# A change to a kernel

A Trainium2 kernel in raw Bass. Each change is traced through the code before it is run; then its result is given, and at the end why.

## The inputs

From the reference program:

~~~python
D_MODEL = 1024
BATCH = 1
SEQ = 256
DEPTH = 2
N_A = DEPTH // 2
N_B = DEPTH - N_A
LRU_WIDTH = D_MODEL
LRU_HEADS = 8
LRU_BLOCK = LRU_WIDTH // LRU_HEADS
LRU_CONV = 4
LRU_C = 8.0
N_HEADS = 8
HEAD_DIM = D_MODEL // N_HEADS
Q_BLOCK = 128
D_FF = 3 * D_MODEL
FFN_CONV = 3
DN_ALPHA = (2 * DEPTH) ** 0.25
DN_BETA = (8 * DEPTH) ** -0.25
LN_EPS = 1e-5
GRID_W = 64
CTX_LEN = 256
A_GROUPS = 4
A_GROUP_DIM = 128
A_WIDTH = A_GROUPS * A_GROUP_DIM
B_WIDTH = 512
CONV_WIDTH = 31
CONV_PAD = (CONV_WIDTH - 1) // 2
AB_IN = A_WIDTH + 2 * B_WIDTH
AB_MIX = A_WIDTH + B_WIDTH
C_HEADS = 4
C_KV_HEADS = 2
C_GROUP = C_HEADS // C_KV_HEADS
C_HEAD_DIM = 128
C_WIDTH = C_HEADS * C_HEAD_DIM
C_KV_WIDTH = C_KV_HEADS * C_HEAD_DIM
D_HEADS = 4
D_NOPE = 128
D_ROPE = 64
D_V = 128
Q_LORA = 384
KV_LORA = 256
D_WIDTH = D_HEADS * D_V
CD_IN = C_WIDTH + 2 * C_KV_WIDTH + Q_LORA + KV_LORA + D_ROPE
CD_MIX = C_WIDTH + D_WIDTH
ROPE_THETA = 10000.0
N_GROUPS = 4
EXPERTS_PER_GROUP = 8
TOP_K = 2
def setup_inputs(seed=0):
    out = dict(first_inputs(seed))
    for name, value in second_inputs(seed + 1).items():
        if name != "x":
            out[name + "_2"] = value
    return out
def setup_inputs(seed=0):
    import zlib
    import numpy as np
    out = dict(_drawn_inputs(seed))
    spreads = {}
    factors = {'lru_b_in': 3.617,
     'lru_conv_b': 4.266,
     'lru_b_gates': 8.0,
     'lru_b_out': 6.014,
     'ffn_conv_b': 6.565,
     'ctx_2': 3.014,
     'norm_mix_g_2': 3.889,
     'conv_b_2': 7.22,
     'conv_norm_g_2': 5.1,
     'q_norm_g_2': 8.0,
     'k_norm_g_2': 8.0,
     'cq_norm_g_2': 8.0,
     'ckv_norm_g_2': 8.0,
     'router_grp_b_2': 8.0,
     'router_exp_b_2': 5.64}
    for name, (base, spread) in spreads.items():
        noise = np.random.default_rng([zlib.crc32(name.encode()), seed]).standard_normal(out[name].shape)
        drawn = base * np.exp(spread * noise) if base else spread * noise
        out[name] = __import__('jax').numpy.asarray(drawn.astype(out[name].dtype))
    for name, factor in factors.items():
        out[name] = (out[name] * factor).astype(out[name].dtype)
    return out
~~~

## The kernel

This version passes the check below. Parts that the changes do not touch are left out, as marked.

~~~python
from contextlib import ExitStack
import numpy as np
import concourse.bass as bass
from concourse import mybir
ALU = mybir.AluOpType
ACT = mybir.ActivationFunctionType
AX = mybir.AxisListType
F32 = mybir.dt.float32
BF16 = mybir.dt.bfloat16
I32 = mybir.dt.int32
ds = bass.ds
P = 128
D = 1024
KT = D // P
S = 256
# ... lines 16 to 23 left out
MSLOTS = 6
ALPHA = (2 * 2) ** 0.25
LN_EPS = 1e-5
RMS_EPS = 1e-6
NMOD = 6
NE = 32
NG = 4
EFF = 512
B = 64
NTOK = [2 * S, S]
NBLK = [2 * (((2 * n + NE * B) // B + 1) // 2) for n in NTOK]
# ... lines 35 to 37 left out
VEC = {}
_at = 0
for _name, _cols in [
# ... lines 41 to 44 left out
    ("ckv_g", 2), ("final_g", 8),
]:
    VEC[_name] = _at
    _at += _cols
NVEC = _at
TAB = {}
_at = 0
# ... lines 52 to 58 stand in the diff
NTAB = _at
def tables():
    t = np.zeros((P, NTAB), np.float32)
    p = np.arange(P)
    put = lambda name, a: t.__setitem__((slice(0, a.shape[0]), slice(TAB[name], TAB[name] + a.shape[1])), a)
    put("ident", np.eye(P))
    put("suffix", (p[:, None] >= p[None, :]).astype(np.float64))
# ... lines 66 to 76 left out
    for name, dim in (("c", 128), ("d", 64)):
        nf = dim // 4
        inv = (np.float32(10000.0) ** (-np.arange(nf, dtype=np.float32) / np.float32(nf))).astype(np.float32)
        a = np.concatenate([inv[:, None] * row[None], inv[:, None] * col[None]], 0).astype(np.float64)
        cos, sin = np.repeat(np.cos(a), 2, 0), np.repeat(np.sin(a), 2, 0)
        sin[0::2] *= -1
        put("cos_" + name, cos)
# ... lines 84 to 90 stand in the diff
    def __init__(self, eng, sem):
        self.eng, self.sem, self.n, self.turn, self.per, self.start = eng, sem, 0, None, 0, 0
    def mark(self, ins):
        self.n += 1
        ins.then_inc(self.sem, 1)
        return self.n
    def wait(self, n):
        if self.turn is None:
            self.eng.wait_ge(self.sem, n)
        else:
            self.eng.wait_ge(self.sem, self.turn * self.per + n)
    def __call__(self, ins):
        self.wait(self.mark(ins))
    def loop(self, turn, per):
        self.turn, self.per, self.start = turn, per, self.n
    def end_loop(self, turns=None):
        assert self.n - self.start == self.per, (self.n - self.start, self.per)
        self.turn = None
        if turns is not None:
            self.n = self.start + self.per * turns
def build(nc, a, upto=99):
    ctx = ExitStack()
    with ctx:
        def sb(name, shape, dt=F32):
            return ctx.enter_context(nc.sbuf_tensor(name, shape, dt))
# ... lines 116 to 119 left out
        ring = sb("ring", [P, MSLOTS, KT * CH])
        X = sb("X", [P, KT, N2])
        H = sb("H", [P, KT, N2])
        S1 = sb("S1", [P, KT, N2])
        S2 = sb("S2", [P, KT, N2])
        S3 = sb("S3", [P, KT, N2])
        vec = sb("vec", [P, NVEC])
        tab = sb("tab", [P, NTAB])
        std = sb("std", [P, 2, N2])
        modv = sb("modv", [P, 2, 48, 2])
        gsv = sb("gsv", [P, 4, KT, 2])
        cs = sb("cs", [P, 16])
        sp = sb("sp", [P, 8, 8])
        rw = sb("rw", [P, 2, KT, 36])
        rb = sb("rb", [1, 2, 36])
# ... lines 135 to 143 stand in the diff
            return tab[0:rows, TAB[name] + off:TAB[name] + off + n]
        def vc(name, i=0, n=1):
            return vec[:, VEC[name] + i:VEC[name] + i + n]
        ident, ones = tabv("ident", P), tabv("ones", P)
        def flat(t):
            return t[:, :, :].rearrange("p a n -> p (a n)")
        def part(t, off, *dims):
            n = int(np.prod(dims))
            v = flat(t)[:, off:off + n]
            if len(dims) == 2:
                return v.rearrange("p (a b) -> p a b", a=dims[0])
            if len(dims) == 3:
# ... lines 156 to 164 stand in the diff
        slot_of, nth, prev, _users = [], [], [], {}
        def add(name, sources, slots):
            c0[name] = len(chunks)
            for src, s_ in zip(sources, slots, strict=True):
                c = len(chunks)
# ... lines 170 to 195 left out
            return ring[:, s, 0:k * n].rearrange("p (k n) -> p k n", k=k)
        w_landed = sems("w_landed", SLOTS)
        full, free = sems("bank_full", 4), sems("bank_free", 4)
        u0, n_units = {}, 0
# ... lines 200 to 206 stand in the diff
            n_units += n
        def bank(u, n=2 * S):
            return T[:, u % 4, 0:n]
        def pair(u):
            return T[:, u % 4, :].rearrange("p (a n) -> p a n", a=2)
        def take(pe, u):
            if u >= 4:
                pe.wait_ge(free[u % 4], u // 4)
        def got(eng, u):
            eng.wait_ge(full[u % 4], u // 4 + 1)
        def read(eng, u):
            eng.wait_ge(free[u % 4], u // 4 + 1)
# ... lines 219 to 247 left out
        ln_std, ln_nrm, x_ready = sem("ln_std"), sem("ln_nrm"), sem("x_ready")
# ... lines 249 to 252 left out
        gs_ready = sem("gs_ready")
        n_sq, n_ms, n_std, n_nrm, h_ready = sem("n_sq"), sem("n_ms"), sem("n_std"), sem("n_nrm"), sem("h_ready")
        cv_ready, cv_used = sem("cv_ready"), sem("cv_used")
        yc_ready, yn_ready, yb_ready = sem("yc_ready"), sem("yn_ready"), sem("yb_ready")
# ... lines 257 to 264 stand in the diff
        so_m, so_n = sem("so_m"), sem("so_n")
        block = ctx.enter_context(nc.Block())
        N_CONST, N_LATE = 2, 5
        att_order, att_u = pipelined(NH, u0["att"])
        so_order, so_u = pipelined(16, u0["soft"])
        def turns(eng, l):
            n = [eng.value_load(plan[0:1, j, 0:1], min_val=1, max_val=NBLK[j] // 2) for j in range(l + 1)]
            return (0, n[0]) if l == 0 else (n[0], n[0] + n[1])
        def turn_of_layer(i, t0, l):
            return i if l == 0 else nc.s_assert_within(i - t0, 0, NBLK[l] // 2 - 1, skip_runtime_bounds_check_because=
                                                       "the loop runs from t0 over at most that many turns")
        ybr, xp, xbr, gi, gr, av = (part(S1, 0, 8, S), part(S1, 2048, 8, S), part(S2, 0, 8, S),
                                    part(S2, 2048, 8, S), part(S3, 0, 8, S), part(S3, 2048, 8, S))
        m2, uu, hs = part(H, 0, 8, S), part(H, 2048, 8, S), part(S1, 2048, 8, S)
        hy, lo = part(S3, 0, 8, S), part(S2, 2048, 8, S)
        lns, lxc, lsq = part(H, 0, 8, S), part(S3, 2048, 8, S), part(S3, 0, 8, S)
        hab, gT = part(S1, 0, 2, 2, S), part(S1, 1024, 2, S)
        macc = part(S1, 1536, 2, 2, CH)
        kT, vv, qT, oT = part(S1, 0, 8, S), part(S1, 2048, 2, D), part(S2, 0, 8, S), part(S2, 2048, 8, S)
        zs, ze, zl, zw = part(S3, 0, 2, 512), part(S3, 1024, 2, 512), part(S3, 2048, 2, 512), part(S3, 3072, 2, 512)
# ... lines 285 to 292 stand in the diff
        kn, vD = part(S3, 0, 4, 512), part(S3, 2048, 4, 512)
        rtmp = part(H, 0, 4, 512)
        pp, pt, oo = part(H, 0, 2, 512), part(H, 1024, 2, 512), part(H, 2048, 8, S)
        def kt8(t, k, n=S):
            return t[:, k, 0:n]
        TT = [NTOK[l] // P for l in range(2)]
        nsq0 = [0, 4, 6, 10, 14, 18]
        ACT_F = ACT.Identity
        @block.sync
        def _(sp_):
            def released(c, i=0):
                for l in range(2):
                    j = c - c0[f"ffn{l}"]
                    if 0 <= j < 5 * NJ:
                        t = j // 5
                        if j % 5 < 2:
                            sp_.wait_ge(f_full, i * 8 + (24 * l + 4 * t + 4))
                        elif j % 5 < 4:
                            sp_.wait_ge(mod_acc_ready, i * 4 + (2 * NJ * l + 2 * t + j % 5 - 1))
                        else:
                            sp_.wait_ge(g_used, i * 8 + (24 * l + 4 * t + 6))
                        return
                u = last_unit[c]
                sp_.wait_ge(full[u % 4], u // 4 + 1)
            def static(c):
# ... lines 318 to 321 left out
                sp_.dma_start(slot(c, k, n), src).then_inc(w_landed[slot_of[c]], 16)
            def ffn(l):
                base = c0[f"ffn{l}"]
# ... lines 325 to 328 left out
                def load(i, p, j, peeled=False):
# ... lines 330 to 337 left out
                    sp_.dma_start(slot(c, src.shape[1], src.shape[2]), src).then_inc(w_landed[slot_of[c]], 16)
# ... lines 339 to 349 left out
            def moe(l):
# ... lines 351 to 353 left out
                def load(m, w):
                    src = w.rearrange("e (k p) n -> p (e k) n", p=P)
                    sp_.dma_start(mslot(m, src.shape[1], src.shape[2]), src).then_inc(r["landed"][m], 16)
                for j in range(3):
                    load(j, weights[j][l][0:1])
                sp_.wait_ge(r["planned"], l + 1)
                t0, t1 = turns(sp_, l)
                def expert(i, at, s):
                    e = sp_.value_load(plan[0:1, l, ds(at * 2 + (1 + s), 1)], min_val=0, max_val=NE - 1)
                    for j, w in enumerate(weights):
                        if j < 2:
                            sp_.wait_ge(r["m_full"], 2 * i + (s + 1))
# ... lines 366 to 373 stand in the diff
                    for s in range(2):
                        expert(i, at, s)
                if l == 0:
                    sp_.wait_ge(r["y_full"], t1 * 2 + 2)
                    for t in range(TT[0]):
                        sp_.wait_ge(r["cg"][t], 32)
# ... lines 380 to 391 left out
            sp_.wait_ge(s_out, 16)
        @block.tensor
        def _(pe):
            def landed(c):
                pe.wait_ge(w_landed[slot_of[c]], 16 * nth[c])
            def dense(c, n_tiles, rhs, u, width, k_tiles=KT, n=CH, m0=0):
                w = slot(c, k_tiles, n)
                per = 512 // width
                for m in range(n_tiles):
# ... lines 401 to 406 left out
                    if m % per == per - 1 or m == n_tiles - 1:
                        ins.then_inc(full[(u + m // per) % 4], 1)
# ... lines 409 to 421 left out
            def ffn(l):
                base = c0[f"ffn{l}"]
# ... lines 424 to 429 left out
                with pe.Fori(0, NJ // 2) as i:
                  for p in range(2):
                    ca, cb, cd = (base + 5 * p + j for j in (0, 1, 4))
# ... lines 433 to 447 left out
                    pe.wait_ge(w_landed[slot_of[cb]], i * 16 + 16 * nth[cb])
# ... lines 449 to 475 left out
            def route(l):
                tt = TT[l]
                for t in range(tt):
                    for hf in range(2):
# ... lines 480 to 484 left out
                        ins.then_inc(full[u % 4], 1)
# ... lines 486 to 493 left out
                ins.then_inc(full[u % 4], 1)
                pe.wait_ge(r["m_ready"], l + 1)
# ... lines 496 to 502 left out
                ins.then_inc(full[u % 4], 1)
                u += 1
                take(pe, u)
                for t in range(tt):
                    ins = pe.matmul(bank(u)[:, 0:NE], ones, m_[:, t, :], start=(t == 0), stop=(t == tt - 1))
                ins.then_inc(full[u % 4], 1)
            def experts(l):
                pe.wait_ge(r["planned"], l + 1)
                t0, t1 = turns(pe, l)
                if l == 0:
                    pe.sem_inc(r["m_full"], 2)
# ... lines 514 to 524 stand in the diff
                        pe.wait_ge(r["landed"][3 * s], 16 * i + 16)
                        pe.wait_ge(r["landed"][3 * s + 1], 16 * i + 16)
                        pe.wait_ge(r["xT"], i + (l + 2))
                        for k in range(KT):
                            for c in range(2):
                                ins = pe.matmul(T[c * B:(c + 1) * B, s, :].rearrange("p (a n) -> p a n", a=2),
                                                xgT[:, k, s * B:(s + 1) * B],
                                                ring[:, 3 * s:3 * s + 2, k * CH + c * 256:k * CH + (c + 1) * 256],
                                                start=(k == 0), stop=(k == KT - 1))
                        ins.then_inc(r["m_full"], 1)
                        if s == 1:
                            turn_tokens(i + 1)
                        pe.wait_ge(r["hm"], 2 * i + (s + 1))
                        for j in range(2):
                            ins = pe.transpose(T[:, 2, j * P:(j + 1) * P], hm[:, s, j * P:(j + 1) * P], ident)
                        ins.then_inc(r["hT_full"], 1)
                        pe.wait_ge(r["landed"][3 * s + 2], 16 * i + 16)
                        pe.wait_ge(r["m_act"], 2 * i + (s + 1))
                        pe.wait_ge(r["hT"], 2 * i + (s + 1))
# ... lines 544 to 549 left out
                        ins.then_inc(r["y_full"], 1)
            def combine(l):
                tt = TT[l]
                pe.wait_ge(r["cb"], 4 + 2 * l)
                per = 4 // tt
                for k in range(KT):
# ... lines 556 to 562 left out
                    if k % per == per - 1:
                        ins.then_inc(full[u % 4], 1)
# ... lines 565 to 570 left out
            for h in range(8):
# ... lines 572 to 577 left out
                ins.then_inc(full[u % 4], 1)
# ... lines 579 to 587 left out
            if upto >= 2:
# ... lines 589 to 592 left out
                for j in range(2):
                    c = c0["kv"] + 2 + j
                    landed(c)
                    for t in range(2):
# ... lines 597 to 601 left out
                        ins.then_inc(full[u % 4], 1)
# ... lines 603 to 607 left out
                for what, h in att_order:
# ... lines 609 to 626 left out
                    ins.then_inc(full[u % 4], 1)
# ... lines 628 to 636 left out
            if upto >= 4:
# ... lines 638 to 645 left out
                for g in range(4):
                    for st in range(2):
# ... lines 648 to 652 left out
                        ins.then_inc(full[u % 4], 1)
                for g in range(4):
# ... lines 655 to 663 left out
                    ins.then_inc(full[u % 4], 1)
# ... lines 665 to 677 left out
            if upto >= 6:
# ... lines 679 to 685 left out
                for t in range(4):
# ... lines 687 to 691 left out
                    if t % 2 == 1:
                        ins.then_inc(full[(u + 4 + t // 2) % 4], 1)
# ... lines 694 to 696 left out
                landed(c + 3)
                dense(c + 3, 1, lambda k: H[:, k, :], u + 9, N2, n=192)
                take(pe, u + 10)
                for k in range(KT):
                    ins = pe.matmul(bank(u + 10)[0:64, :], slot(c + 3, KT, 192)[:, k, P:192], H[:, k, :],
# ... lines 702 to 727 stand in the diff
                wq = slot(c, 3, 768)
                for h in range(4):
                    if h % 2 == 0:
                        take(pe, u + h // 2)
                    for k in range(3):
                        ins = pe.matmul(pair(u + h // 2)[:, h % 2, :], wq[:, k, h * 192:h * 192 + P], cq[:, k, :],
                                        start=(k == 0), stop=(k == 2))
                    if h % 2 == 1:
                        ins.then_inc(full[(u + h // 2) % 4], 1)
                for h in range(4):
# ... lines 738 to 742 left out
                    if h % 2 == 1:
                        ins.then_inc(full[(u + 2 + h // 2) % 4], 1)
                u, c = u0["ukv"], c0["ukv"]
                landed(c)
                pe.wait_ge(cd_n, 2)
                wk = slot(c, 2, D)
                for h in range(4):
# ... lines 750 to 753 left out
                    ins.then_inc(full[(u + h) % 4], 1)
                for t in range(4):
                    take(pe, u + 4 + t)
                    for k in range(2):
                        ins = pe.matmul(bank(u + 4 + t).rearrange("p (h d) -> p h d", h=4),
                                        ckv[:, k, t * P:(t + 1) * P],
# ... lines 760 to 765 stand in the diff
                    take(pe, u + j)
                    rhs = part(S2, 2560 + 512 * j, 512)[0:64, :] if j < 2 else kr[0:64, 0:S]
                    pe.matmul(bank(u + j, 512 if j < 2 else S)[0:64, :], tabv("swap", 64, rows=64), rhs,
                              start=True, stop=True).then_inc(full[(u + j) % 4], 1)
                pe.wait_ge(cd_rot, 2)
                read(pe, u0["ukv"] + 7)
                for what, n in so_order:
# ... lines 773 to 793 left out
                    ins.then_inc(full[u % 4], 1)
# ... lines 795 to 807 left out
        def _(act):
            own = Chain(act, act_own)
            A = nc.scalar.activation
            def layer_norm(i):
                for j in range(4):
                    if j == 0:
                        act.wait_ge(ln_xc, i + 1)
                    A(lsq[:, 2 * j:2 * j + 2, :], lxc[:, 2 * j:2 * j + 2, :], ACT.Square).then_inc(ln_sq, 1)
                act.wait_ge(ln_var, i + 1)
                A(std[:, 0, 0:S], T[:, 7, 0:S], ACT.Sqrt, scale=1.0 / D, bias=LN_EPS).then_inc(ln_std, 1)
                for k in range(KT):
                    act.wait_ge(ln_nrm, 8 * i + k + 1)
                    A(x1[:, k, :], lns[:, k, :], ACT_F, bias=vc("ln_b", 8 * i + k)).then_inc(x_ready, 1)
            def ffn(l):
                with act.Fori(0, NJ // 2) as i:
                    for t, m in ((t, t % 4) for t in range(8)):
                        for h in range(2):
                            cw = 3 * 48 * l + 2 * 48 + 24 * h + t
                            cb = 48 * l + 24 * h + t
# ... lines 827 to 829 left out
                            A(hab[:, m % 2, h, :], T[:, m % 2, h * S:(h + 1) * S], ACT_F,
                              scale=vec[:, ds(i * 8 + (VEC["ffn_conv_w"] + cw), 1)],
                              bias=vec[:, ds(i * 8 + (VEC["ffn_conv_b"] + cb), 1)]).then_inc(f_id, 1)
                        act.wait_ge(f_conv, i * 8 + (24 * l + t + 3))
                        A(hab[:, m % 2, 0, :], hab[:, m % 2, 0, :], ACT.Gelu_apprx_tanh).then_inc(f_gelu, 1)
            def norm(r, src, k_tiles=KT, n=N2, sq=S1, off=0, wait=None, shift=None):
                for j in range(k_tiles // 2):
                    if wait is not None:
                        wait(2 * j + 1)
                    A(sq[:, off + 2 * j:off + 2 * j + 2, 0:n], src[:, 2 * j:2 * j + 2, 0:n],
                      ACT.Square).then_inc(n_sq, 1)
                act.wait_ge(n_ms, r + 1)
                A(std[:, 0, 0:n], T[:, 7, 0:n], ACT.Sqrt, scale=1.0 / (k_tiles * P), bias=RMS_EPS).then_inc(n_std, 1)
                if shift is not None:
                    l, w, q = shift
                    streams = n // S
                    for k in range(KT):
                        act.wait_ge(n_nrm, 8 * q + k + 1)
                        for v in range(streams):
                            ins = A(H[:, k, v * S:(v + 1) * S], H[:, k, v * S:(v + 1) * S], ACT_F,
                                    bias=modv[:, l, 24 * w + k, v:v + 1])
                        ins.then_inc(h_ready, 1)
            def evac(u, out, n=512, rows=P, in_=None, scale=1.0, func=ACT_F, bias=0.0):
                got(act, u)
                A(out, bank(u, n)[0:rows, :] if in_ is None else in_, func, scale=scale, bias=bias)\
                    .then_inc(free[u % 4], 1)
            def route(l):
                tt = TT[l]
# ... lines 858 to 860 left out
                act.wait_ge(r["ge"], l + 1)
                A(rt[:, 512:512 + 5 * tt], rt[:, 512:512 + 5 * tt], ACT.Exp).then_inc(r["gx"], 1)
            def experts(l):
                nc.scalar.preload_act_table(ACT.Silu)
                act.wait_ge(r["planned"], l + 1)
                t0, t1 = turns(act, l)
                if l == 0:
# ... lines 868 to 873 stand in the diff
                        act.wait_ge(r["m_full"], 2 * i + (s + 3))
                        A(sg[:, s, :], T[:, s, 0:256], ACT.Silu).then_inc(r["sg"], 1)
                        act.wait_ge(r["y_st"][s], 32 * i + 32)
                        act.wait_ge(r["y_full"], 2 * i + (s + 3))
                        A(yb[:, s, :], T[:, 4 + s, :], ACT.Copy).then_inc(r["m_act"], 1)
                        act.wait_ge(r["m_act"], 2 * i + (s + 3))
                        for n in range(2):
                            act.dma_start(y_rows[ds(at * (2 * B) + s * B, B), n * 512:(n + 1) * 512],
                                          yb[n * B:(n + 1) * B, s, :]).then_inc(r["y_st"][s], 16)
                for s in range(2):
                    act.wait_ge(r["y_st"][s], t1 * 32 + 32)
                act.sem_inc(r["y_all"], 1)
            act.dma_start(x1, a["xT"].rearrange("(k p) n -> p k n", p=P)).then_inc(s_const, 16)
# ... lines 887 to 890 left out
            A(sp[:, 1, :], sp[:, 0, :], ACT.Exp, scale=-1.0).then_inc(s_sp, 1)
            act.wait_ge(s_const, 16 * N_CONST)
            A(cs[:, :], vc("c", 0, 16), ACT.Sigmoid).then_inc(s_cs, 1)
# ... lines 894 to 910 left out
            for k in range(8):
                A(av[:, k, :], gr[:, k, :], ACT.Exp, scale=sp[:, 6, k:k + 1])
                A(m2[:, k, :], gr[:, k, :], ACT.Exp, scale=sp[:, 7, k:k + 1]).then_inc(a_ready, 1)
            act.wait_ge(m2_ready, 1)
            A(m2[:, :, :], m2[:, :, :], ACT.Sqrt).then_inc(mult_ready, 1)
# ... lines 916 to 925 left out
            if upto >= 2:
# ... lines 927 to 931 left out
                for h in range(NH + 2):
                    if h < NH:
# ... lines 934 to 939 left out
                        A(ze[:, h % 2, :], ze[:, h % 2, :], ACT.Ln, bias=1.0).then_inc(at_ln, 1)
                    if 1 <= h <= NH:
                        act.wait_ge(at_e, h)
                        A(zw[:, (h - 1) % 2, :], zw[:, (h - 1) % 2, :], ACT.Exp).then_inc(at_w0, 1)
# ... lines 944 to 949 left out
            if upto >= 4:
# ... lines 951 to 956 left out
                def conv_products(taps):
                    for t in taps:
                        out = S3[:, 4 + t % 4, :] if t else S3[:, 3, :]
                        if t >= 5:
                            act.wait_ge(cv_used, t - 4)
                        A(out.rearrange("p (a n) -> p a n", a=2), U[:, 3, :, t:t + S], ACT_F, scale=vc("conv_w", 4 * t + 3),
                          bias=vc("conv_b", 3) if t == 0 else 0.0).then_inc(cv_ready, 1)
# ... lines 964 to 975 left out
                norm(1, S3, 4, sq=S1, off=4, wait=lambda k: act.wait_ge(yc_ready, 2))
                for m in range(4):
                    act.wait_ge(yn_ready, m + 1)
                    A(S3[:, m, :], S3[:, m, :], ACT.Silu).then_inc(yb_ready, 1)
                norm(2, X, sq=S2, wait=lambda k: read(act, u0["out_ab"] + k), shift=(0, 1, 1))
# ... lines 981 to 983 left out
            if upto >= 6:
                norm(3, X, sq=S2, wait=lambda k: read(act, u0["comb0"] + k), shift=(1, 0, 2))
                u = u0["in_cd"]
                for j in range(2):
                    evac(u + j, part(S1, 512 * j, 512))
                for j in range(2):
                    evac(u + 2 + j, qk[:, 2 + j, :])
                for j in range(2):
                    evac(u + 4 + j, part(S1, 2048 + 512 * j, 512))
                evac(u + 6, part(S1, 3072, 512))
                evac(u + 7, part(S1, 3584, 256), n=256)
# ... lines 995 to 1010 stand in the diff
                for j in range(2):
                    evac(u + 2 + j, part(S2, 2560 + 512 * j, 512)[0:64, :], rows=64)
                u = u0["ukv"]
                for j in range(4):
                    evac(u + j, kn[:, j, :])
                for j in range(4):
                    evac(u + 4 + j, vD[:, j, :])
                for n in range(16 + 2):
                    if n < 16:
                        h = n // 2
                        scale = float(P) ** -0.5 if h < 4 else 192.0 ** -0.5
# ... lines 1022 to 1025 left out
                        A(pp[:, n % 2, :], bank(so_u["a", n]), ACT.Exp, scale=scale, bias=rt[:, 2 * n:2 * n + 1],
                          accum_out=rt[:, 64 + 2 * n:65 + 2 * n]).then_inc(free[so_u["a", n] % 4], 1)
# ... lines 1028 to 1030 left out
                norm(4, X, n=S, wait=lambda k: read(act, u0["out_cd"] + k // 2), shift=(1, 1, 3))
            if upto >= 7:
                route(1)
                experts(1)
                norm(5, X, n=S, sq=S2, wait=lambda k: read(act, u0["comb1"] + k // 2))
        @block.vector
        def _(dve):
            own = Chain(dve, dve_own)
            V = nc.vector
            STT = V.scalar_tensor_tensor
# ... lines 1041 to 1058 left out
            def ffn(l):
                base = c0[f"ffn{l}"]
                if l == 0:
                    dve.sem_inc(f_conv, 2)
                    dve.sem_inc(g_ready, 2)
                    dve.sem_inc(mod_out, 1)
# ... lines 1065 to 1131 left out
            def route(l):
                tt = TT[l]
                for t in range(tt):
                    u = u0[f"rows{l}"] + 2 * t + 1
                    got(dve, u)
                    V.tensor_copy(hrow[:, t, 512:1024], bank(u)).then_inc(free[u % 4], 1)
# ... lines 1138 to 1140 left out
                ge, gap = v3(512, 4), v3(512 + 4 * tt, 1)
# ... lines 1142 to 1145 left out
                iota = lambda w: tab[:, TAB["iota"]:TAB["iota"] + w].unsqueeze(1).to_broadcast([P, tt, w])
# ... lines 1147 to 1169 left out
                V.tensor_tensor(M, oh1, oh2, ALU.add).then_inc(r["m_ready"], 1)
                V.tensor_tensor(gap, m2_, m1, ALU.subtract).then_inc(r["ge"], 1)
                dve.wait_ge(r["gx"], l + 1)
# ... lines 1173 to 1180 left out
                V.tensor_copy(cnt, bank(u + 1, NE)).then_inc(free[(u + 1) % 4], 1)
# ... lines 1182 to 1191 left out
                V.tensor_tensor(tmp, bank(u, n).rearrange("p (t e) -> p t e", t=tt),
                                st.unsqueeze(1).to_broadcast([P, tt, NE]), ALU.add).then_inc(free[u % 4], 1)
# ... lines 1194 to 1196 left out
                own(V.tensor_reduce(gm, oh1, AX.X, ALU.add))
                own(V.tensor_reduce(gi_, oh2, AX.X, ALU.add))
                own(V.tensor_copy(dst[:, 0:tt, 0:1], gm))
                V.tensor_copy(dst[:, 0:tt, 1:2], gi_).then_inc(r["dest"], 1)
                nb_ = NBLK[l]
# ... lines 1202 to 1208 stand in the diff
                own(V.tensor_scalar(fl[:, 1:nb_ + 1], fl[:, 1:nb_ + 1], float(NE - 1), None, ALU.min))
                own(V.tensor_scalar(cmp_[:, 0, 0:nb_ // 2], io[:, 0:nb_ // 2], 2.0, ends[0:1, NE - 1:NE], ALU.mult,
                                    ALU.is_lt))
                own(V.tensor_reduce(fl[:, 0:1], cmp_[:, 0, 0:nb_ // 2], AX.X, ALU.add))
                V.tensor_copy(plan[0:1, l, 0:nb_ + 1], fl).then_inc(r["planned"], 1)
            def tmp_th(nth):
                return rt[:, 384:384 + NE * nth].rearrange("p (e j) -> p e j", e=NE)
            def experts(l):
                dve.wait_ge(r["planned"], l + 1)
# ... lines 1218 to 1234 stand in the diff
                w1, w2 = v3(740), v3(744)
                g0, g1 = part(S1, 0, 4, D), part(S2, 0, 4, D)
                for t in range(tt):
                    dve.wait_ge(r["cg"][t], 32 * (l + 1))
                    own(V.tensor_scalar(g0[:, t, :], g0[:, t, :], w1[:, t:t + 1], None, ALU.mult))
                    STT(out=g0[:, t, :], in0=g1[:, t, :], scalar=w2[:, t:t + 1], in1=g0[:, t, :],
                        op0=ALU.mult, op1=ALU.add).then_inc(r["cb"], 1)
# ... lines 1242 to 1268 left out
            V.tensor_tensor(cs[:, :], cs[:, :], vc("c", 0, 16), ALU.mult).then_inc(s_cs, 1)
# ... lines 1270 to 1300 left out
            if upto >= 2:
# ... lines 1302 to 1307 left out
                mask = tabv("mask", 512)
                for h in range(NH + 1):
# ... lines 1310 to 1318 left out
                    if h >= 1:
                        b = (h - 1) % 2
                        dve.wait_ge(at_w0, h)
                        V.tensor_tensor(zw[:, b, :], zw[:, b, :], mask, ALU.mult).then_inc(at_w, 1)
# ... lines 1323 to 1337 left out
            if upto >= 4:
# ... lines 1339 to 1345 left out
                dve.sem_inc(gs_ready, 1)
# ... lines 1347 to 1369 left out
                dve.sem_inc(yc_ready, 1)
# ... lines 1371 to 1379 left out
                norm(2, lambda k, v: gsv[:, 1, k, v:v + 1])
            if upto >= 5:
                route(0)
                experts(0)
# ... lines 1384 to 1406 stand in the diff
                    got(dve, u + j)
                    x_ = part(S1, 512 * j, 2, S) if j < 2 else qk[:, 2:4, 0:S]
                    t1 = rtmp[:, j, :].rearrange("p (a n) -> p a n", a=2)
                    cos = tabv("cos_c", S).unsqueeze(1).to_broadcast([P, 2, S])
                    sin = tabv("sin_c", S).unsqueeze(1).to_broadcast([P, 2, S])
                    ins = V.tensor_tensor(t1, pair(u + j), sin, ALU.mult)
# ... lines 1413 to 1420 left out
                for j in range(3):
# ... lines 1422 to 1424 left out
                    t1 = rtmp[0:64, 3, 0:w * S].rearrange("p (a n) -> p a n", a=w)
# ... lines 1426 to 1436 left out
                for n in range(16 + 1):
                    if n < 16:
                        scale = float(P) ** -0.5 if n // 2 < 4 else 192.0 ** -0.5
# ... lines 1440 to 1467 left out
        def _(pool):
            own = Chain(pool, pool_own)
            pool.wait_ge(s_tab, 16)
            for dst_, src in (
                (X[:, :, S:N2], a["ctxT"].rearrange("(k p) n -> p k n", p=P)),
                (rw[:, 0], a["router_w"][0].rearrange("(k p) n -> p k n", p=P)),
                (rw[:, 1], a["router_w"][1].rearrange("(k p) n -> p k n", p=P)),
# ... lines 1475 to 1485 stand in the diff
            y_init = y_rows.rearrange("(q p b) (a n) -> q p (b a) n", q=4, p=P, n=CH // 2)
            for q in range(4):
                pool.dma_start(y_init[q], zv.unsqueeze(1).to_broadcast([P, y_init.shape[2], CH // 2]))\
                    .then_inc(r["zeroed"], 16)
            if upto >= 4:
                for t in range(1, CONV):
                    pool.wait_ge(cv_ready, t + 1)
                    ins = pool.tensor_tensor(S3[:, 3, :], S3[:, 3, :], S3[:, 4 + t % 4, :], ALU.add)
# ... lines 1494 to 1533 stand in the diff
                    for k in range(2):
                        pool.indirect_dma_start(g[k][:, t, :], None, y_rows,
                                                bass.IndirectOffsetOnAxis(ap=dst[:, t, k:k + 1], axis=0))\
                            .then_inc(r["cg"][t], 16)
            if upto >= 5: moe(0)
# ... lines 1539 to 1584 left out
~~~

## The check

Each version is built for the chip and then run in the instruction-level simulator with its race detector on. The run must end, and the outputs must be finite and agree with the reference within bounds. A version can fail by a data race, a semaphore race, a deadlock, NaN or inf, wrong values, a read of memory that it has not written, or a refusal by the build. The simulator fills memory that was never written with NaN and refuses most reads of bytes that still belong to an earlier tile.

## Change 1, to the kernel above

~~~diff
--- before.py
+++ after.py
@@ -52,7 +52,7 @@
 for _name, _cols in [
     ("ident", 128), ("suffix", 128), ("before", 128), ("ones", 128), ("swap", 128), ("dft_d", 256),
     ("cos_l", 512), ("sin_l", 512), ("cos_c", 256), ("sin_c", 256), ("cos_d", 256), ("sin_d", 256),
-    ("mask", 512), ("iota", 64), ("thresh", 8),
+    ("mask", 512), ("iota", 128), ("thresh", 8),
 ]:
     TAB[_name] = _at
     _at += _cols
@@ -84,7 +84,7 @@
         put("sin_" + name, sin)
     k = np.arange(S).reshape(2, P).T
     put("mask", (k[:, :, None] < l[None, None, :]).astype(np.float64).reshape(P, 2 * S))
-    put("iota", np.tile(np.arange(64), (P, 1)).astype(np.float64))
+    put("iota", np.tile(p, (P, 1)).astype(np.float64))
     put("thresh", np.tile(np.arange(8) * B, (P, 1)).astype(np.float64))
     return t
 class Chain:
@@ -135,9 +135,6 @@
         zb = sb("zb", [P, CH], BF16)
         rt = sb("rt", [P, 1024])
         dst = sb("dst", [P, 4, 2], I32)
-        tok = sb("tok", [P, 4], I32)
-        zi = sb("zi", [P, NBLK[0] // 2 + 1], I32)
-        ix = sb("ix", [P, 1], I32)
         plan = sb("plan", [1, 2, 64], I32)
         T = ctx.enter_context(nc.psum_tensor("T", [P, 8, 512], F32))
         def tabv(name, n, off=0, rows=P):
@@ -156,9 +153,7 @@
                 return v.rearrange("p (a b c) -> p a b c", a=dims[0], b=dims[1])
             return v
         x1 = X[:, :, 0:S]
-        h_rows = [nc.dram_tensor(f"h_rows{l}", (NTOK[l], D), F32, kind="Internal").ap() for l in range(2)]
         y_rows = nc.dram_tensor("y_rows", (max(NBLK) * B, D), F32, kind="Internal").ap()
-        row_tok = [nc.dram_tensor(f"row_tok{l}", ((NBLK[l] + 2) * B, 1), I32, kind="Internal").ap() for l in range(2)]
         def cols(w, n0, n):
             return w[:, n0:n0 + n].rearrange("(k p) n -> p k n", p=P)
         chunks, c0 = [], {}
@@ -200,7 +195,7 @@
         for name, n in [("lru_in", 8), ("gates", 8), ("lru_out", 4), ("k", 4), ("v", 4), ("q", 4),
                         ("att", 3 * NH), ("attn_out", 4), ("in_ab", 12), ("dft1", 8), ("dft2", 4), ("out_ab", 8),
                         ("rows0", 8), ("logit0", 1), ("rank0", 2), ("comb0", 8),
-                        ("in_cd", 11), ("ss", 6), ("rope_c", 3), ("uq", 4), ("ukv", 8), ("rope_d", 3),
+                        ("in_cd", 11), ("ss", 6), ("uq", 4), ("ukv", 8), ("rope_c", 3), ("rope_d", 3),
                         ("soft", 48), ("out_cd", 4),
                         ("rows1", 4), ("logit1", 1), ("rank1", 2), ("comb1", 4)]:
             u0[name] = n_units
@@ -257,8 +252,8 @@
         act_own, dve_own, pool_own = sem("act_own"), sem("dve_own"), sem("pool_own")
         s_out = sem("s_out")
         r = {k: sem(k) for k in (
-            "rows_st", "ge", "gx", "m_ready", "dest", "planned", "zeroed", "scat", "m_full", "sg", "hm", "hT_full", "hT", "xT", "tr",
-            "y_full", "m_act", "gathers", "y_all", "cb", "xg", "ixl")}
+            "ge", "gx", "m_ready", "dest", "planned", "zeroed", "m_full", "sg", "hm", "hT_full", "hT", "xT", "tr",
+            "y_full", "m_act", "oh", "oh_own", "xT_all", "y_all", "cb")}
         for k, n in (("landed", MSLOTS), ("y_st", 2), ("cg", 4)):
             r[k] = sems(k, n)
         cd_sq, cd_qk, cd_n, cd_rot = sem("cd_sq"), sem("cd_qk"), sem("cd_n"), sem("cd_rot")
@@ -285,8 +280,9 @@
         U = part(S2, 0, 4, 2, S + 2 * PADC)
         fa = part(H, 0, 4, 4, 256)
         hrow = part(S2, 0, 4, D)
-        xg, yb = part(S3, 0, D), part(S3, 1024, 2, 512)
+        yb = part(S3, 1024, 2, 512)
         xgT, sg, hm, hT = part(S1, 0, 8, P), part(S1, 1024, 2, 256), part(S1, 1536, 2, 256), part(S1, 2048, 2, 256)
+        onehot = part(S1, 2560, 4, P)
         qk, vC, cq = part(S1, 0, 4, 512), part(S1, 2048, 4, 256), part(S1, 3072, 3, S)
         ckv, kr, qn, qr = part(S2, 0, 2, 512), part(S2, 1024, 512), part(S2, 1536, 4, S), part(S2, 2560, 4, S)
         cdsq, cdr = part(S3, 0, 4, 512), part(H, 2048, 4, 512)
@@ -366,8 +362,6 @@
                         else:
                             sp_.wait_ge(r["y_full"], 2 * i + (s + 1))
                         load(3 * s + j, w[l][ds(e, 1)])
-                sp_.wait_ge(r["xg"], 16 * t0 + 16 * (1 + l))
-                sp_.wait_ge(r["planned"], l + 1)
                 expert(t0, 0, 1)
                 with sp_.Fori(t0 + 1, t1) as i:
                     at = turn_of_layer(i, t0, l)
@@ -514,11 +508,16 @@
                     pe.sem_inc(r["y_full"], 2)
                 def turn_tokens(i):
                     pe.wait_ge(r["xT"], i + (l + 1))
-                    pe.wait_ge(r["xg"], i * 16 + 16 * (1 + l))
+                    pe.wait_ge(r["oh"], i + (l + 1))
                     for k in range(KT):
-                        ins = pe.transpose(T[:, 6 + k // 4, (k % 4) * P:(k % 4 + 1) * P],
-                                           xg[:, k * P:(k + 1) * P], ident)
+                        for t in range(TT[l]):
+                            ins = pe.matmul(T[:, 6 + k // 4, (k % 4) * P:(k % 4 + 1) * P],
+                                            hrow[:, t, k * P:(k + 1) * P], onehot[:, t, :],
+                                            start=(t == 0), stop=(t == TT[l] - 1))
                     ins.then_inc(r["tr"], 1)
+                for j in range(1, 5):
+                    if 2 * TT[l] >= j:
+                        read(pe, u0[f"rows{l}"] + 2 * TT[l] - j)
                 turn_tokens(t0)
                 with pe.Fori(t0, t1) as i:
                     for s in range(2):
@@ -702,26 +701,20 @@
                                     start=(k == 0), stop=(k == KT - 1))
                 ins.then_inc(full[(u + 10) % 4], 1)
                 u = u0["ss"]
+                take(pe, u)
                 pe.wait_ge(cd_sq, 1)
+                for k in range(3):
+                    ins = pe.matmul(bank(u, S), ones, part(S3, 2048, 3, S)[:, k, :], start=(k == 0), stop=(k == 2))
+                ins.then_inc(full[u % 4], 1)
+                take(pe, u + 1)
+                for k in range(2):
+                    ins = pe.matmul(bank(u + 1), ones, part(S3, 3072, 2, 512)[:, k, :], start=(k == 0), stop=(k == 1))
+                ins.then_inc(full[(u + 1) % 4], 1)
+                pe.wait_ge(cd_sq, 2)
                 for j in range(4):
-                    take(pe, u + j)
-                    pe.matmul(bank(u + j), ones, cdsq[:, j, :], start=True, stop=True).then_inc(full[(u + j) % 4], 1)
-                take(pe, u + 4)
-                pe.wait_ge(cd_sq, 2)
-                for k in range(3):
-                    ins = pe.matmul(bank(u + 4, S), ones, part(S3, 2048, 3, S)[:, k, :], start=(k == 0), stop=(k == 2))
-                ins.then_inc(full[(u + 4) % 4], 1)
-                take(pe, u + 5)
-                for k in range(2):
-                    ins = pe.matmul(bank(u + 5), ones, part(S3, 3072, 2, 512)[:, k, :], start=(k == 0), stop=(k == 1))
-                ins.then_inc(full[(u + 5) % 4], 1)
-                u = u0["rope_c"]
-                pe.wait_ge(cd_qk, 1)
-                for j in range(3):
-                    take(pe, u + j)
-                    rhs = qk[:, j, :] if j < 2 else qk[:, 2:4, 0:S]
-                    out = bank(u + j) if j < 2 else pair(u + j)
-                    pe.matmul(out, tabv("swap", P), rhs, start=True, stop=True).then_inc(full[(u + j) % 4], 1)
+                    take(pe, u + 2 + j)
+                    pe.matmul(bank(u + 2 + j), ones, cdsq[:, j, :], start=True, stop=True)\
+                        .then_inc(full[(u + 2 + j) % 4], 1)
                 u, c = u0["uq"], c0["uq"]
                 landed(c)
                 pe.wait_ge(cd_n, 1)
@@ -760,6 +753,13 @@
                                         wk[:, k, :].rearrange("p (h d) -> p h d", h=4)[:, :, P:256],
                                         start=(k == 0), stop=(k == 1))
                     ins.then_inc(full[(u + 4 + t) % 4], 1)
+                u = u0["rope_c"]
+                pe.wait_ge(cd_qk, 1)
+                for j in range(3):
+                    take(pe, u + j)
+                    rhs = qk[:, j, :] if j < 2 else qk[:, 2:4, 0:S]
+                    out = bank(u + j) if j < 2 else pair(u + j)
+                    pe.matmul(out, tabv("swap", P), rhs, start=True, stop=True).then_inc(full[(u + j) % 4], 1)
                 u = u0["rope_d"]
                 read(pe, u0["uq"] + 3)
                 for j in range(3):
@@ -868,6 +868,7 @@
                     for s in range(2):
                         act.sem_inc(r["y_st"][s], 32)
                     act.sem_inc(r["m_act"], 2)
+                act.wait_ge(r["zeroed"], 16 * 4)
                 with act.Fori(t0, t1) as i:
                     at = turn_of_layer(i, t0, l)
                     for s in range(2):
@@ -995,16 +996,15 @@
                 for j in range(2):
                     evac(u + 8 + j, ckv[:, j, :])
                 evac(u + 10, kr[0:64, :], rows=64)
-                read(act, u + 3)
-                A(flat(S3)[:, 0:2048], flat(S1)[:, 0:2048], ACT.Square).then_inc(cd_sq, 1)
                 read(act, u + 10)
                 A(part(S3, 2048, 768), part(S1, 3072, 768), ACT.Square)
                 A(part(S3, 3072, 1024), part(S2, 0, 1024), ACT.Square).then_inc(cd_sq, 1)
+                A(flat(S3)[:, 0:2048], flat(S1)[:, 0:2048], ACT.Square).then_inc(cd_sq, 1)
                 u = u0["ss"]
+                evac(u, std[:, 0, 0:S], n=S, func=ACT.Sqrt, scale=1.0 / 384, bias=RMS_EPS)
+                evac(u + 1, std[:, 1, :], func=ACT.Sqrt, scale=1.0 / 256, bias=RMS_EPS)
                 for j in range(4):
-                    evac(u + j, cdr[:, j, :], func=ACT.Sqrt, scale=1.0 / P, bias=RMS_EPS)
-                evac(u + 4, std[:, 0, 0:S], n=S, func=ACT.Sqrt, scale=1.0 / 384, bias=RMS_EPS)
-                evac(u + 5, std[:, 1, :], func=ACT.Sqrt, scale=1.0 / 256, bias=RMS_EPS)
+                    evac(u + 2 + j, cdr[:, j, :], func=ACT.Sqrt, scale=1.0 / P, bias=RMS_EPS)
                 u = u0["uq"]
                 for j in range(2):
                     evac(u + j, part(S2, 1536 + 512 * j, 512))
@@ -1202,7 +1202,8 @@
                 cmp_ = flat(H)[0:1, 0:nb_ * NE].rearrange("p (b e) -> p b e", b=nb_)
                 io = tab[0:1, TAB["iota"]:TAB["iota"] + nb_]
                 fl = rt[0:1, 880:880 + nb_ + 1]
-                dve.wait_ge(r["rows_st"], 16 * (l + 1))
+                for j in range(1, 3):
+                    read(dve, u0[f"rows{l}"] + 2 * tt - j)
                 own(V.tensor_tensor(cmp_, ends[0:1, :].unsqueeze(1).to_broadcast([1, nb_, NE]),
                                     io.unsqueeze(2).to_broadcast([1, nb_, NE]), ALU.is_le))
                 own(V.tensor_reduce(fl[:, 1:nb_ + 1].unsqueeze(2), cmp_, AX.X, ALU.add))
@@ -1218,17 +1219,34 @@
                 t0, t1 = turns(dve, l)
                 if l == 0:
                     dve.sem_inc(r["xT"], 1)
+                rel = rt[:, 720:728]
+                def rows(turn, n):
+                    step = 4 // TT[l]
+                    for t in range(TT[l]):
+                        oh = onehot[:, t, :]
+                        V.tensor_scalar(oh, tabv("iota", P), rel[:, t:t + 1], None, ALU.is_equal)\
+                            .then_inc(r["oh_own"], step)
+                        dve.wait_ge(r["oh_own"], (0 if turn is None else turn * 5) + (n + step * (t + 1)))
+                        ins = STT(out=oh, in0=tabv("iota", P), scalar=rel[:, 4 + t:5 + t], in1=oh, op0=ALU.is_equal,
+                                  op1=ALU.add)
+                    ins.then_inc(r["oh"], 1)
                 def tokens(i):
                     dve.wait_ge(r["tr"], i + (l + 1))
                     V.tensor_copy(part(S1, 0, 2, 512), T[:, 6:8, :]).then_inc(r["xT"], 1)
+                rows(t0 if l else None, 4 * l)
                 tokens(t0)
                 with dve.Fori(t0, t1) as i:
+                    V.tensor_scalar(rel, rel, -float(P), None, ALU.add).then_inc(r["oh_own"], 1)
+                    dve.wait_ge(r["oh_own"], i * 5 + (4 * l + 5))
+                    rows(i, 4 * l + 5)
                     for s in range(2):
                         dve.wait_ge(r["sg"], 2 * i + (s + 1))
                         V.tensor_tensor(hm[:, s, :], sg[:, s, :], T[:, s, 256:512], ALU.mult).then_inc(r["hm"], 1)
                         dve.wait_ge(r["hT_full"], 2 * i + (s + 1))
                         V.tensor_copy(hT[:, s, :], T[:, 2, 0:256]).then_inc(r["hT"], 1)
                     tokens(i + 1)
+                dve.wait_ge(r["xT"], t1 + (l + 2))
+                dve.sem_inc(r["xT_all"], 1)
             def combine(l):
                 tt = TT[l]
                 v3 = lambda off: rt[:, off:off + tt]
@@ -1384,23 +1402,23 @@
                 combine(0)
             if upto >= 6:
                 norm(3, lambda k, v: gsv[:, 2, k, v:v + 1])
-                read(dve, u0["ss"] + 3)
+                read(dve, u0["ss"] + 1)
+                own(V.reciprocal(std[:, 0, 0:S], std[:, 0, 0:S]))
+                for k in range(3):
+                    ins = STT(out=cq[:, k, :], in0=cq[:, k, :], scalar=vc("cq_g", k), in1=std[:, 0, 0:S],
+                              op0=ALU.mult, op1=ALU.mult)
+                ins.then_inc(cd_n, 1)
+                own(V.reciprocal(std[:, 1, :], std[:, 1, :]))
+                for k in range(2):
+                    ins = STT(out=ckv[:, k, :], in0=ckv[:, k, :], scalar=vc("ckv_g", k), in1=std[:, 1, :],
+                              op0=ALU.mult, op1=ALU.mult)
+                ins.then_inc(cd_n, 1)
+                read(dve, u0["ss"] + 5)
                 own(V.reciprocal(cdr, cdr))
                 own(STT(out=part(S1, 0, 1024), in0=part(S1, 0, 1024), scalar=vc("q_g"), in1=part(H, 2048, 1024),
                         op0=ALU.mult, op1=ALU.mult))
                 STT(out=part(S1, 1024, 1024), in0=part(S1, 1024, 1024), scalar=vc("k_g"), in1=part(H, 3072, 1024),
                     op0=ALU.mult, op1=ALU.mult).then_inc(cd_qk, 1)
-                read(dve, u0["ss"] + 5)
-                own(V.reciprocal(std[:, 0, 0:S], std[:, 0, 0:S]))
-                own(V.reciprocal(std[:, 1, :], std[:, 1, :]))
-                for k in range(3):
-                    ins = STT(out=cq[:, k, :], in0=cq[:, k, :], scalar=vc("cq_g", k), in1=std[:, 0, 0:S],
-                              op0=ALU.mult, op1=ALU.mult)
-                ins.then_inc(cd_n, 1)
-                for k in range(2):
-                    ins = STT(out=ckv[:, k, :], in0=ckv[:, k, :], scalar=vc("ckv_g", k), in1=std[:, 1, :],
-                              op0=ALU.mult, op1=ALU.mult)
-                ins.then_inc(cd_n, 1)
                 u = u0["rope_c"]
                 dve.wait_ge(cd_qk, 1)
                 for j in range(3):
@@ -1475,11 +1493,6 @@
                 (rb[:, 0], a["router_b"][0:1]), (rb[:, 1], a["router_b"][1:2]),
             ):
                 pool.dma_start(dst_, src).then_inc(s_late, 16)
-            own(pool.memset(zi[:, :], 0))
-            for l in range(2):
-                pool.dma_start(row_tok[l].rearrange("(p b) o -> p (b o)", p=P), zi[:, 0:NBLK[l] // 2 + 1])\
-                    .then_inc(r["zeroed"], 16)
-            own(pool.iota(tok[:, :], pattern=[[P, 4]], base=0, channel_multiplier=1))
             pool.wait_ge(s_zero, 1)
             pool.wait_ge(x_ready, 32)
             zv = zb[:, :].bitcast(F32)
@@ -1494,40 +1507,14 @@
                     if t < CONV - 1:
                         ins.then_inc(cv_used, 1)
                         pool.wait_ge(cv_used, t)
+                        pool.wait_ge(cv_used, t)
                     else:
                         ins.then_inc(yc_ready, 1)
             def moe(l):
                 tt = TT[l]
-                for j in (2, 1):
-                    read(pool, u0[f"rows{l}"] + 2 * tt - j)
-                pool.dma_start(h_rows[l].rearrange("(t p) n -> p t n", p=P), hrow[:, 0:tt, :])\
-                    .then_inc(r["rows_st"], 16)
-                pool.wait_ge(r["zeroed"], 16 * 6)
+                pool.wait_ge(r["zeroed"], 16 * 4)
                 pool.wait_ge(r["dest"], l + 1)
-                for t in range(tt):
-                    for k in range(2):
-                        pool.indirect_dma_start(row_tok[l], bass.IndirectOffsetOnAxis(ap=dst[:, t, k:k + 1], axis=0),
-                                                tok[:, t:t + 1], None).then_inc(r["scat"], 16)
-                pool.wait_ge(r["scat"], 128 + 64 * l)
-                pool.wait_ge(r["rows_st"], 16 * (l + 1))
-                pool.wait_ge(r["planned"], l + 1)
-                t0, t1 = turns(pool, l)
-                def gather(i, at):
-                    pool.dma_start(ix[:, :], row_tok[l][at, :]).then_inc(r["ixl"], 16)
-                    pool.wait_ge(r["ixl"], i * 16 + 16 * (1 + l))
-                    pool.sem_inc(r["gathers"], 1)
-                    pool.indirect_dma_start(xg, None, h_rows[l], bass.IndirectOffsetOnAxis(ap=ix[:, 0:1], axis=0))\
-                        .then_inc(r["xg"], 16)
-                if l == 1:
-                    pool.wait_ge(r["tr"], t0 + 1)
-                    pool.sem_inc(r["gathers"], 1)
-                gather(t0, slice(0, P))
-                with pool.Fori(t0, t1) as i:
-                    at = turn_of_layer(i, t0, l)
-                    pool.wait_ge(r["tr"], i + (l + 1))
-                    gather(i + 1, ds(at * P + P, P))
-                pool.wait_ge(r["xT"], t1 + (l + 2))
-                pool.sem_inc(r["gathers"], 1)
+                pool.wait_ge(r["xT_all"], l + 1)
                 pool.wait_ge(r["y_all"], l + 1)
                 g = [part(S1, 0, 4, D), part(S2, 0, 4, D)]
                 for t in range(tt):
~~~

### Trace

1. Hunks in order.
- `iota` grows from 64 to 128 columns of `tab`.
- `tok`, `zi`, `ix` go (SBUF).
- `h_rows`, `row_tok` go (DRAM).
- `rope_c` units move behind `ukv` in `u0`.
- Semaphores: `rows_st`, `scat`, `gathers`, `xg`, `ixl` go; `oh`, `oh_own`, `xT_all` come.
- `xg` goes; `onehot` is S1 2560..3071.
- SP drops waits on `xg` and a repeated `planned`.
- PE: transposes of `xg` become matmuls of `hrow` with `onehot` into banks 6, 7; four `read`s added.
- PE: `ss` reordered, `rope_c` after `ukv`.
- ACT: a `zeroed` wait; squares and evacuations reordered.
- DVE: reads of `rows` units replace `rows_st`; `rows()` builds one-hots from `rt[:, 720:728]`; `xT_all`; the q/k normalisation follows cq/ckv.
- Pool: initialisation, scatter and gather go; `zeroed` is 64; a `cv_used` wait is doubled.

2. Space. `tab` grows 256 B; `zi` (25 x 4 B), `tok` (16 B) and `ix` (4 B) leave, so the growth is 136 B, or a little less with padding. Lines 116 to 119 and `NVEC` are left out, so no total can be formed. The table write has width 128 in a 128-wide slot; `p` is `np.arange(P)` in the printed part. Readers take 48 or 40 columns (`NBLK`), fewer through the `iota` lambda in `route`, or 128 through `tabv("iota", P)`. Closed.

3. Is the new product the old transpose? `hrow[:, t, kP:(k+1)P]` is the stationary operand, tokens by features; `onehot[:, t, :]` is tokens by 128 rows. The result is features by rows, the layout that `xgT` had. Each k group runs t=0 with start through the last t before the next begins. The Trainium skill's PSUM page says that a group's first matmul clears bits, not data, over the bank; the earlier k columns are already complete, so nothing is lost. Rows without a token become 0 instead of token 0, and no `dst` names them.

4. Who writes `hrow` before PE reads it? ACT and DVE evacuations. PE does `read` on units rows+7..rows+4 for l=0 and rows+3..rows+0 for l=1. Those four cover all four banks, and earlier units on a bank have smaller counts. S2 stays untouched until the gather into `g[1]`.

5. `oh_own`, layer 0: step 1. Before the loop the waits are 1, 2, 3, 4. Turn 0: the subtraction makes 5, wait 5; rows wait 6, 7, 8, 9. Turn 1: 10, then 11..14. End: 4+5n0. Layer 1: step 2, `rows(t0, 4)` waits 5n0+6 and 5n0+8, with the counter at 5n0+4 before. Turn n0: 5n0+9, wait i*5+9; rows wait +11, +13. The next turn reaches 5(n0+1)+9. A middle turn i=n0+3 starts from 5i+8, its subtraction gives 5i+9. All exact, and only one engine increments.

6. Can a VectorE instruction increment by `step` = 2? The skill overview says compute semaphores increment by 1. Most printed compute completions use 1; larger steps appear on `sem_inc` and DMAs. The skill names no refusal by the build for a value of 2. The simulated count in step 5 needs exactly 2. This remains a risk rather than a shown failure.

7. `oh`: layer 0 before the loop gives 1, and `turn_tokens(0)` waits 1. Turn i gives i+2, and `turn_tokens(i+1)` waits i+2. Layer 1 starts at n0+1, becomes n0+2, and `turn_tokens(n0)` waits n0+2. The last trip prepares one extra turn on both sides; its matches address no real row.
Could `rows(i)` overwrite a one-hot that PE still reads? `tokens(i)` has waited `tr >= i+(l+1)`, incremented by the last matmul of that turn. Closed.

8. `rel` hazards. The subtraction is waited for before its use. The first `tensor_scalar` of `oh` is waited for before STT reads it. The subtraction writes `rel` after older STT reads: the last STT raises `oh`, PE waits for `oh` in `turn_tokens` before the matmuls that raise `tr`, and `tokens` waits for `tr` before the next subtraction, so this write follows the reads. `gm` and `gi_` are written through `own`. That they lie at 720 and 724 is in left-out lines; the neighbours `v3(740)` and `v3(744)` fit such a layout. For l=1 columns 722, 723, 726 and 727 hold old finite data and are unread. Printed scratch, 384..640 and 880..928, stays clear.

9. Is S1 2560 free when `rows` first writes? Only `planned` precedes it. DVE has got the logit and rank units from PE, whose matmuls complete in order after the norm's reads of S1. For layer 1, norm 4's squares in S1 are likewise read by PE before `n_ms`. Closed.

10. `cmp_` overwrites H on partition 0. `rows_st` used to stand before it. DVE has already got the logits and ranks, later than PE's reads of H, and it also reads rows units 2tt-1 and 2tt-2. Closed.

11. `xT`: layer 0 ends at 1+1+n0 = n0+2, and DVE waits t1+2. Layer 1 ends at t1+3, and it waits t1+3. Then `xT_all` is l+1. Pool also waits `y_all`, which follows all `y_st` completions. Thus PE's reads of `hrow`, `onehot`, `xgT` and `hT` are finished before gathers fill S1 and S2. `tr`, `xT` and `oh` form no cycle: `rows(i)` waits only on its own engine.

12. `zeroed`: four DMAs of 16 give 64. ACT waits 64 before its first `y_rows` write, which covers the lost chain through Pool. Layer 1's writes follow `planned` = 2, after DVE's `cg` waits.

13. SP without `xg`: `expert(t0, 0, 1)` still waits `m_full` 2*t0+2 and `y_full`. `planned` was waited for before `turns`, so the `plan` read is ordered. PE has passed earlier dense reads of the ring by `planned`. The Pool's doubled `cv_used` wait repeats a satisfied value.

14. Squares: `read(act, u+3)` is gone, but the S1 0..2047 square now follows `read(act, u+10)`, issued after all evacuations; ScalarE is strict FIFO, so units u..u+3 are complete. `cd_sq` 1 covers cq and ckv squares, and 2 covers `cdsq`. PE waits match. Is `cdr` in H free? ACT gets `ss` units first, after PE's `in_cd` reads.

15. DVE reads ss+1 before using `std`; ss+0 is the older ACT op. In-place cq and ckv writes follow ACT's squares, which precede evacuation ss+1. `cd_n` 1 is cq for `uq`, 2 is ckv for `ukv`. `read(ss+5)` covers all four `cdr` rows.

16. Unit order: PE runs ss, uq, ukv, rope_c, rope_d, as in `u0`; the total is unchanged. rope_c takes wait for ukv+4..6, freed by ACT. rope_d takes wait for ukv+7, then rope_c+0 and +1, freed by DVE, which needs only `cd_qk` and issued rope_c matmuls. ACT's `kn` and `vD` overwrite the S3 squares after ukv is full, hence after PE's ss reads. No cycle and no overlap appears.

17. Weighing: every counter closes exactly and every moved buffer has an ordering edge. The riskiest new access is the rewriting of `onehot` in the loop, closed by `dve.wait_ge(r["tr"], i + (l + 1))`. Residual doubt lies with the increment of 2 and with the left-out places of `gm` and `gi_`. A pass is the forecast.

Verdict before the run: it passes the check (chance of passing: 82 in 100).

### Result

The version passed the check.

## Why change 1 passed

A near version failed with a data race:

~~~text
RaceCondition: Single-core race (core 0)
WRITE(y_rows) without proper synchronization with prior op WRITE(y_rows) that updates zeroed to 16, but this WRITE only waited on zeroed >= 0. Both are SDMA packets (numbered per (queue, engine) ring, over the whole run, in the order their producers registered them): prior is packets on SWDGE queue 0 (qPoolDynamic) engines 0,1,2,3,4,5,6,7,8,9,10,11,12,13,14,15 (#5 on engine 0); current is packets on HWDGE queue of Activation (qActDynamicHW) engines 0,1,2,3,4,5,6,7,8,9,10,11,12,13,14,15 (#3 on engine 0): different DMA queues, and nothing but a waited semaphore orders packets across queues. Reme [cut]
[cut]
~~~

From that version to this one (the hunks that bear on the fault; 3 others are left out):

~~~diff
--- before.py
+++ after.py
@@ -869,4 +869,5 @@
                         act.sem_inc(r["y_st"][s], 32)
                     act.sem_inc(r["m_act"], 2)
+                act.wait_ge(r["zeroed"], 16 * 4)
                 with act.Fori(t0, t1) as i:
                     at = turn_of_layer(i, t0, l)
~~~

The weakest place is `y_rows`. Pool zeroes it with four DMAs on `r["zeroed"]`, and ACT later stores expert rows there with `act.dma_start(y_rows[...])` on another queue.

Before change 1 the order ran through Pool: its wait for `zeroed` at 16 * 6 came before the scatter and `gather`. The gather raised `xg`, and PE's first tokens, then its matmuls, then ACT's stores followed. Change 1 removes that chain. Pool's remaining `pool.wait_ge(r["zeroed"], 16 * 4)` orders nothing on ACT before the loop.

What keeps it right is `act.wait_ge(r["zeroed"], 16 * 4)` before ACT's loop. Four DMAs of 16 make 64, so the wait needs all four complete.

The near version lacks exactly that line. Its message names a Pool write of `y_rows` that brings `zeroed` to 16 against an Activation-queue write that "only waited on zeroed >= 0". The rule is in the message: only a waited semaphore orders packets across queues. The Trainium skill's DMA page agrees: a dependent DMA needs a wait on the first one's completion semaphore. On a chip a late zero could replace an expert row (not run).

The trace in hindsight. The forecast was right. Step 12 decided it: it names "the lost chain through Pool" and the 64 that replaces it. Step 17 named the `onehot` rewrite as riskiest, and its ordering line does hold.

Step 8 is false where it says columns 722, 723, 726 and 727 "are unread" for l=1: `V.tensor_scalar(rel, rel, -float(P), None, ALU.add)` reads all eight columns 720..727. Only `rows` skips those four, so the result is unharmed.

Steps 8 and 10 rested partly on left-out lines, for `gm`/`gi_` and for the logit operands. The pass settles the place of `gm` and `gi_` and, for the checker only, step 6's increment of 2.

To carry over. When a change removes a gather or scatter whose waits also carried an ordering for another buffer, list each wait that goes, and check that every DMA writer of an initialised DRAM tensor on another queue still waits for the full initialisation count.
